# A change to a kernel

A Trainium2 kernel in Tile. Each change is traced through the code before it is run; then its result is given, and at the end why.

## The inputs

From the reference program:

~~~python
D_MODEL = 1024
BATCH = 1
SEQ = 512
DEPTH = 1
CONV_CH = 512
CONV_GROUPS = 8
CONV_K = 3
N_HEADS = 8
N_KV_GROUPS = 2
HEADS_PER_GROUP = N_HEADS // N_KV_GROUPS
HEAD_DIM = 64
ATTN_WIDTH = N_HEADS * HEAD_DIM
KV_WIDTH = N_KV_GROUPS * HEAD_DIM
MIX_WIDTH = CONV_CH + ATTN_WIDTH
ROPE_THETA = 500000.0
ROT_DIM = HEAD_DIM // 4
CMP_BLOCK = 32
CMP_STRIDE = 16
CMP_HIDDEN = 256
SLC_BLOCK = 64
SLC_TOP_N = 16
WINDOW = 512
Q_BLOCK = 128
D_FF = 2816
MACARON_W = 0.5
N_MOD = 9
IN_WIDTH = 3 * CONV_CH + ATTN_WIDTH + 6 * KV_WIDTH + 3 * N_HEADS
EPS = 1e-6
NEG = -1e30
BIG = 1e9
kernel_name = "hymba_conv_nsa_macaron_adaln"
_drawn_inputs = setup_inputs
def setup_inputs(seed: int = 0) -> dict:
    key = jax.random.key(seed)
    ks = jax.random.split(key, 32)
    f32 = jnp.float32
    def nrm(k, shape, s):
        return jax.random.normal(k, shape, f32) * s
    def gain(k, shape):
        return 1.0 + 0.02 * jax.random.normal(k, shape, f32)
    L, D = DEPTH, D_MODEL
    return {
        "x": nrm(ks[0], (BATCH, SEQ, D), 1.0),
        "c": nrm(ks[1], (BATCH, D), 1.0),
        "positions": jnp.tile(jnp.arange(SEQ, dtype=jnp.int32)[None, :], (BATCH, 1)),
        "w_ada": nrm(ks[2], (L, D, N_MOD * D), 0.5 * D ** -0.5),
        "b_ada": nrm(ks[3], (L, N_MOD * D), 0.1),
        "g_ffn1": gain(ks[4], (L, D)),
        "w1_gate": nrm(ks[5], (L, D, D_FF), D ** -0.5),
        "w1_up": nrm(ks[6], (L, D, D_FF), D ** -0.5),
        "w1_down": nrm(ks[7], (L, D_FF, D), D_FF ** -0.5),
        "g_mix": gain(ks[8], (L, D)),
        "w_in": nrm(ks[9], (L, D, IN_WIDTH), D ** -0.5),
        "conv_w": nrm(ks[10], (L, CONV_K, CONV_CH), CONV_K ** -0.5),
        "cmp_pos_k": nrm(ks[11], (L, CMP_BLOCK, HEAD_DIM), 0.5),
        "cmp_pos_v": nrm(ks[12], (L, CMP_BLOCK, HEAD_DIM), 0.5),
        "w_cmpk1": nrm(ks[13], (L, CMP_BLOCK * HEAD_DIM, CMP_HIDDEN), (CMP_BLOCK * HEAD_DIM) ** -0.5),
        "w_cmpk2": nrm(ks[14], (L, CMP_HIDDEN, HEAD_DIM), CMP_HIDDEN ** -0.5),
        "w_cmpv1": nrm(ks[15], (L, CMP_BLOCK * HEAD_DIM, CMP_HIDDEN), (CMP_BLOCK * HEAD_DIM) ** -0.5),
        "w_cmpv2": nrm(ks[16], (L, CMP_HIDDEN, HEAD_DIM), CMP_HIDDEN ** -0.5),
        "g_out_conv": gain(ks[17], (L, CONV_CH)),
        "g_out_attn": gain(ks[18], (L, ATTN_WIDTH)),
        "w_out": nrm(ks[19], (L, MIX_WIDTH, D), MIX_WIDTH ** -0.5),
        "g_ffn2": gain(ks[20], (L, D)),
        "w2_gate": nrm(ks[21], (L, D, D_FF), D ** -0.5),
        "w2_up": nrm(ks[22], (L, D, D_FF), D ** -0.5),
        "w2_down": nrm(ks[23], (L, D_FF, D), D_FF ** -0.5),
        "g_final": gain(ks[24], (D,)),
    }
def setup_inputs(seed=0):
    import zlib
    import numpy as np
    out = dict(_drawn_inputs(seed))
    spreads = {}
    factors = {'g_ffn1': 8.0,
     'g_mix': 6.878,
     'cmp_pos_k': 4.955,
     'g_out_conv': 64.0,
     'g_out_attn': 64.0,
     'g_ffn2': 23.005,
     'g_final': 8.067,
     'cmp_pos_v': 5.009}
    for name, (base, spread) in spreads.items():
        noise = np.random.default_rng([zlib.crc32(name.encode()), seed]).standard_normal(out[name].shape)
        drawn = base * np.exp(spread * noise) if base else spread * noise
        out[name] = __import__('jax').numpy.asarray(drawn.astype(out[name].dtype))
    for name, factor in factors.items():
        out[name] = (out[name] * factor).astype(out[name].dtype)
    return out
~~~

## The kernel

This version passes the check below. Parts that the changes do not touch are left out, as marked.

~~~python
import heapq
import math
from contextlib import ExitStack
import numpy as np
import concourse.bass as bass
import concourse.tile as tile
from concourse import mybir
from concourse._compat import with_exitstack
F32 = mybir.dt.float32
F32R = mybir.dt.float32r
BF16 = mybir.dt.bfloat16
I32 = mybir.dt.int32
AF = mybir.ActivationFunctionType
OP = mybir.AluOpType
AX = mybir.AxisListType
PSUM = bass.MemoryType.PSUM
P = 128
T = 512
D = 1024
DK = D // P
F = 2816
FK = F // P
FH = FK // 2
NB = T // P
HD = 64
NPAIR = 4
SCALE = HD ** -0.5
EPS = 1e-6
NEG = -1e30
NC_CMP = 31
UNIT = 1024
GRP = 3
DEBUG = False
TAU0, TAU = 9.0, 9.8
MAGIC = 1.5 * 2.0 ** 23
PI2_1 = 6.28125
PI2_2 = round((2 * math.pi - PI2_1) * 2 ** 21) / 2 ** 21
PI2_3 = 2 * math.pi - PI2_1 - PI2_2
_COLS = {}
_at = 0
for _n, _w in (("c", 8), ("b", 72), ("g1", 8), ("gm", 8), ("g2", 8), ("gf", 8), ("gc", 4), ("ga", 4),
               ("cw", 12), ("pk", 32), ("pv", 32), ("w2k", 128), ("w2v", 128)):
    _COLS[_n] = (_at, _w)
    _at += _w
N_COLS = _at
_CON = {}
_at = 0
for _n, _w in (("ident", 128), ("rot", 128), ("mask", 128), ("valid", 128), ("blk", 2), ("one", 1),
               ("freq", 1), ("sgn", 1), ("isrot", 1), ("eps", 1), ("halfpi", 1)):
    _CON[_n] = (_at, _w)
    _at += _w
N_CON = _at
class Flow:
    def __init__(self):
        self.now, self.n, self.q, self.inside = 0.0, 0, [], False
    def at(self, delay, f, *args):
        self.n += 1
        heapq.heappush(self.q, (self.now + delay, self.n, f, args))
    def chain(self, *steps):
        (delay, f), rest = steps[0], steps[1:]
        def go():
            f()
            if rest:
                self.chain(*rest)
        self.at(delay, go)
    def tick(self, cost):
        self.now += cost
        if not self.inside:
            self.run(self.now)
    def run(self, until):
        self.inside = True
        while self.q and self.q[0][0] <= until:
            t, _, f, args = heapq.heappop(self.q)
            self.now = max(self.now, t)
            f(*args)
            until = max(until, self.now) if until < 1e9 else until
        self.inside = False
    def finish(self):
        self.run(1e12)
@with_exitstack
def tile_hymba_layer(ctx: ExitStack, tc: tile.TileContext, xT, pos, cols_d, con_d, wa0, wa1, f1a, f1b, f1d,
                     wia, wib, wiv, wc1, woa, wob, f2a, f2b, f2d, out):
    nc = tc.nc
    pass
    const = ctx.enter_context(tc.tile_pool(name="const", bufs=1))
    wp = ctx.enter_context(tc.tile_pool(name="wp", bufs=4))
    hp = ctx.enter_context(tc.tile_pool(name="hp", bufs=1))
    sp = ctx.enter_context(tc.tile_pool(name="sp", bufs=2))
    ps = ctx.enter_context(tc.tile_pool(name="ps", bufs=1, space=PSUM))
    flow = Flow()
    FULL = slice(0, T)
    HALVES = (slice(0, T // 2), slice(T // 2, T))
    def bank(i, shape=(P, T)):
        return ps.tile(list(shape), F32, name=f"b{i}")
    def mm(o, lhsT, rhs, start, stop):
        n = rhs.free_size()
        nc.tensor.matmul(o, lhsT, rhs, start=start, stop=stop)
        flow.tick(max(n / 2400, 0.085) if lhsT.dtype != F32 else max(n / 600, 0.2))
    def mm3(o, w, x_, start, stop):
        n = x_[0].free_size()
        nc.tensor.matmul(o, w[0], x_[0], start=start, stop=False)
        nc.tensor.matmul(o, w[0], x_[1], start=False, stop=False)
        nc.tensor.matmul(o, w[1], x_[0], start=False, stop=stop)
        flow.tick(3 * max(n / 2400, 0.09))
    def transpose(o, i, ident):
        nc.tensor.transpose(o, i, ident)
        flow.tick(0.109)
    class Weights:
        def __init__(self, units):
            self.units, self.raw, self.tiles = units, {}, {}
            self.loaded = self.made = self.used = self.freed = 0
            self.ahead = 3
        def load(self):
            src, n = self.units[self.loaded][0], self.units[self.loaded][0].shape[-1]
            w = wp.tile([P, UNIT], F32, name="raw")
            nc.sync.dma_start(w[:, :n], src)
            self.raw[self.loaded] = w
            self.loaded += 1
        def make(self):
            src, eng = self.units[self.made]
            n = src.shape[-1]
            w = self.raw.pop(self.made)
            hi = wp.tile([P, UNIT], F32R, name="whi")
            lo = wp.tile([P, UNIT], F32R, name="wlo")
            nc.scalar.activation(hi[:, :n], w[:, :n], AF.Copy)
            eng.tensor_sub(lo[:, :n], w[:, :n], hi[:, :n].bitcast(F32))
            self.tiles[self.made] = (hi, lo)
            self.made += 1
        def pump(self):
            while self.made < min(self.freed + 4, self.used + self.ahead, len(self.units)):
                if self.loaded <= self.made:
                    self.load()
                self.make()
            while self.loaded < min(self.made + 4, len(self.units)):
                self.load()
        def next(self, keep=False):
            if not keep:
                self.freed = self.used
            i = self.used
            self.used += 1
            self.pump()
            return self.tiles[i]
        def free(self, n):
            self.freed += n
            self.pump()
    DV, PO = nc.vector, nc.gpsimd
    def ffn_units(wa, wb, wd, first):
        u = [(wa[d], first) for d in range(DK)]
        u += [(wb[f - GRP, i], DV) for f in range(GRP, FH) for i in range(2)]
        u += [(wd[0, n], DV) for n in range(FH)]
        u += [(wb[f - GRP, i], DV) for f in range(FH, FK) for i in range(2)]
        return u + [(wd[1, n], DV) for n in range(FH)]
    FILL = ["cv", "q2", "ck"] + [f"c{n}" for n in range(5)] + ["q3"] + [f"c{n}" for n in range(5, 12)]
    mix_units = [(wia[d], PO if d > 3 else DV) for d in range(DK)] + [(wiv[u], PO) for u in range(3)]
    for f in FILL:
        if f in ("cv", "ck"):
            mix_units += [(wc1[int(f == "cv"), u], PO) for u in range(4)]
        else:
            mix_units += [(wib[int(f[1:]) - 2 if f[0] == "q" else 2 + int(f[1:])], PO)]
    mix_units += [(woa[k], PO) for k in range(DK)] + [(wob[d], DV) for d in range(3)]
    W = Weights(ffn_units(f1a, f1b, f1d, PO) + mix_units + ffn_units(f2a, f2b, f2d, DV))
    col = const.tile([P, N_COLS], F32, name="col")
    con = const.tile([P, N_CON], F32, name="con")
    nc.sync.dma_start(col, cols_d)
    x = [const.tile([P, T], F32, name=f"x{d}") for d in range(DK)]
    for d in range(DK):
        (nc.scalar if d % 2 else nc.sync).dma_start(x[d], xT[d])
        if d == 0:
            nc.scalar.dma_start(con, con_d)
    def cv(n, i=0, w=1):
        a = _COLS[n][0] + i
        return col[:, a:a + w]
    def kv(n, i=0, w=None):
        a, full = _CON[n]
        return con[:, a + i:a + i + (full if w is None else w)]
    def split(src, hi, lo):
        nc.scalar.activation(hi, src, AF.Copy)
        nc.vector.tensor_sub(lo, src, hi.bitcast(F32))
    def rsqrt(v, y, u):
        n = 3
        guess = float(0x5f3759df - (n << 23) - (1 << 31))
        nc.vector.tensor_scalar(y.bitcast(I32), v.bitcast(I32), -0.5, guess, op0=OP.mult, op1=OP.add)
        for i in range(n):
            s = -0.125 * (-2.0) ** i
            nc.vector.scalar_tensor_tensor(u, y, 1.0 / (s * s), y, op0=OP.mult, op1=OP.mult)
            nc.vector.tensor_mul(u, u, v)
            nc.vector.scalar_tensor_tensor(y, u, 3.0, y, op0=OP.subtract, op1=OP.mult)
    cact = const.tile([P, DK], F32, name="cact")
    nc.scalar.activation(cact, cv("c", 0, 8), AF.Silu)
    mod = const.tile([P, 9, DK], F32, name="mod")
    am = const.tile([P, 3, DK], F32, name="am")
    gb = const.tile([P, DK], F32, name="gb")
    nc.vector.scalar_tensor_tensor(gb, cv("b", 8, 8), 1.0, cv("g1", 0, 8), op0=OP.add, op1=OP.mult)
    g8 = {0: "g1", 1: "gm", 2: "g2"}
    class Norm:
        def __init__(self, banks):
            self.s = sp.tile([P, T], F32, name="ssum", bufs=1)
            self.banks, self.rb, self.first = banks, {}, set()
        def add(self, d, ts):
            q = sp.tile([P, T], F32, name="sq")
            new = ts.start not in self.first
            self.first.add(ts.start)
            if ts == FULL:
                self.first |= {h.start for h in HALVES}
            o = self.s if new else q
            nc.scalar.activation(o[:, ts], x[d][:, ts], AF.Square)
            if not new:
                nc.vector.tensor_add(self.s[:, ts], self.s[:, ts], q[:, ts])
        def stats(self, i, ts):
            nb = (ts.stop - ts.start) // P
            self.b = bank(self.banks[i])
            v = sp.tile([P, 3, NB], F32, name="rstd")
            for t in range(nb):
                mm(self.b[:, t:t + 1], self.s[:, ts.start + t * P:ts.start + (t + 1) * P], kv("one"), True, True)
            nc.vector.tensor_scalar(v[:, 0, :nb], self.b[:, :nb], 1.0 / D, EPS, op0=OP.mult, op1=OP.add)
            rsqrt(v[:, 0, :nb], v[:, 1, :nb], v[:, 2, :nb])
            self.r = v
        def rows(self, i, ts):
            nb = (ts.stop - ts.start) // P
            for t in range(nb):
                transpose(self.b[:, t * P:(t + 1) * P], self.r[:, 1, t:t + 1].to_broadcast([P, P]), kv("ident"))
            self.rb[i] = self.b[:, :nb * P]
    hhi, hlo = {}, {}
    def build_h(s, d, ts, rb, between=lambda: None):
        if ts.start == 0:
            hhi[d] = hp.tile([P, T], F32R, name=f"hhi{d}")
            hlo[d] = hp.tile([P, T], F32R, name=f"hlo{d}")
        t = sp.tile([P, T], F32, name="tmp", bufs=3)[:, :ts.stop - ts.start]
        nc.vector.scalar_tensor_tensor(t, x[d][:, ts], am[:, s, d:d + 1], rb, op0=OP.mult, op1=OP.mult)
        sh = mod[:, 3 * s, d:d + 1]
        nc.scalar.activation(hhi[d][:, ts], t, AF.Identity, bias=sh)
        between()
        nc.vector.scalar_tensor_tensor(hlo[d][:, ts], t, sh, hhi[d][:, ts].bitcast(F32), op0=OP.add, op1=OP.subtract)
    def cols(w, j, n=P):
        return w[0][:, j * n:(j + 1) * n], w[1][:, j * n:(j + 1) * n]
    def h_of(d, ts=FULL):
        return hhi[d][:, ts], hlo[d][:, ts]
    def residual(d, a, gate, ts=FULL):
        nc.vector.scalar_tensor_tensor(x[d][:, ts], a[:, ts], gate, x[d][:, ts], op0=OP.mult, op1=OP.add)
    def in_halves(parts, norm):
        for i, ts in enumerate(HALVES):
            for d, f in parts:
                f(ts)
                norm.add(d, ts)
            flow.chain((1.7, lambda i=i, ts=ts: norm.stats(i, ts)), (3.2, lambda i=i, ts=ts: norm.rows(i, ts)))
    def first_group(s, norm):
        order = [(0, 0), (0, 1), (0, 2), (0, 3), (1, 0), (1, 1), (0, 4), (1, 2), (0, 5), (1, 3), (0, 6), (1, 4),
                 (0, 7), (1, 5), (1, 6), (1, 7)]
        accs, ws, built = {}, {}, 0
        for n, (i, d) in enumerate(order):
            while i not in norm.rb:
                assert flow.q
                flow.run(flow.q[0][0])
            while built < min(len(order), n + 3) and order[built][0] in norm.rb:
                j, e = order[built]
                build_h(s, e, HALVES[j], norm.rb[j])
                built += 1
            if i == 0:
                ws[d] = W.next(keep=d > 0)
            ts = HALVES[i]
            for j in range(6):
# ... lines 262 to 267 left out
    def project(a):
        w = W.next()
        for d in range(DK):
            mm3(a, cols(w, d), h_of(d), d == 0, d == DK - 1)
        return a
    def ffn(s, gp, accs, aside=lambda f: None):
        ghi, glo = {}, {}
        turn = [0]
        def acc():
            turn[0] += 1
            return bank((turn[0] - 1) % 6)
        def glu(f, pg, pu):
            sg = gp.tile([P, T], F32, name="sg", bufs=2)
            nc.scalar.activation(sg, pg, AF.Silu)
            g = sp.tile([P, T], F32, name="tmp", bufs=3)
            nc.vector.tensor_mul(g, sg, pu)
            ghi[f] = gp.tile([P, T], F32R, name="ghi", bufs=FH)
            glo[f] = gp.tile([P, T], F32R, name="glo", bufs=FH)
            split(g, ghi[f], glo[f])
        gate = [mod[:, 3 * s + 2, d:d + 1] for d in range(DK)]
        tiles = {}
        def part(half, d, a, ts, keep=False):
            for k in range(FH):
                u, j = divmod(d * FH + k, 8)
                if (half, u) not in tiles:
                    tiles[half, u] = W.next(keep)
                f = half * FH + k
                mm3(a[:, ts], cols(tiles[half, u], j), (ghi[f][:, ts], glo[f][:, ts]), k == 0, k == FH - 1)
            residual(d, a, gate[d], ts)
        for f in range(GRP):
            glu(f, accs[2 * f], accs[2 * f + 1])
        for f in range(GRP, FK):
            if f == FH:
                for d in range(DK):
                    part(0, d, acc(), FULL)
            pg = project(bank(6) if f == GRP else acc())
            pu = project(bank(7) if f == GRP else acc())
            glu(f, pg, pu)
            aside(f)
        norm = Norm((6, 7))
        for d in range(DK - 2):
            part(1, d, bank((d + 4) % 6), FULL)
            norm.add(d, FULL)
        a = {d: bank((d + 4) % 6) for d in (DK - 2, DK - 1)}
        in_halves([(d, lambda ts, d=d: part(1, d, a[d], ts, True)) for d in a], norm)
        return norm
    start = ctx.enter_context(ExitStack())
    ap = start.enter_context(tc.tile_pool(name="ap", bufs=2))
    wf = {}
    def load_first(d):
        wf[d] = ap.tile([P, DK, 2 * P], F32, name="wfirst", bufs=DK)
        nc.sync.dma_start(wf[d], wa0[d])
    norm = Norm((6,))
    for d in range(DK):
        load_first(d)
        if d < 4:
            W.load()
    for d in range(DK):
        norm.add(d, FULL)
    accs = {j: bank(j) for j in range(6)}
    a_of = {}
    def ada_first(d):
        w = wf.pop(d)
        a = ap.tile([P, 4, 2 * P], F32, name="afirst")
        a_of[d] = a
        for k in range(2):
            nc.scalar.activation(a[:, 2 + k], w[:, 6 + k], AF.Copy, scale=cact[:, 6 + k:7 + k])
        for k in range(6):
            o, sc = a[:, k % 2], cact[:, k:k + 1]
            if k < 2:
                nc.vector.tensor_scalar(o, w[:, k], sc, None, op0=OP.mult)
            else:
                nc.vector.scalar_tensor_tensor(o, w[:, k], sc, o, op0=OP.mult, op1=OP.add)
            if k % 2:
                yield
    def modulation(d):
        pc = bank(7, (P, 2))
        for i in range(2):
            for k in range(4):
                mm(pc[:, i:i + 1], a_of[d][:, k, i * P:(i + 1) * P], kv("one"), k == 0, k == 3)
        nc.scalar.activation(am[:, 0, d:d + 1], pc[:, 1:2], AF.Identity, scale=cv("g1", d), bias=gb[:, d:d + 1])
        nc.scalar.activation(mod[:, 0, d:d + 1], pc[:, 0:1], AF.Identity, bias=cv("b", d))
    for _ in ada_first(0):
        pass
    norm.stats(0, FULL)
    norm.rows(0, FULL)
    W.ahead = 1
    W.pump()
    modulation(0)
    for _ in ada_first(1):
        pass
    modulation(1)
    for d in range(DK):
        nxt = iter(ada_first(d + 2) if d + 2 < DK else ())
        build_h(0, d, FULL, norm.rb[0], lambda: next(nxt, None))
        for _ in nxt:
            pass
        w = W.next()
        for j in range(6):
            if j == 3 and d + 2 < DK:
                modulation(d + 2)
            mm3(accs[j], cols(w, j), h_of(d), d == 0, d == DK - 1)
    W.ahead = 3
    start.close()
    order = [2, 4, 3, 5, 7, 6, 8]
    ada_acc = [None]
    aq_exit = ExitStack()
    aq = aq_exit.enter_context(tc.tile_pool(name="aq", bufs=2))
    aw = {}
    AHEAD = 4
    def ada_load(n):
        if n < 7 * DK:
            aw[n] = aq.tile([P, D], F32, name="araw", bufs=AHEAD)
            nc.sync.dma_start(aw[n], wa1[n // DK, n % DK])
    def ada_step(n):
        i, k = divmod(n, DK)
        w = aw.pop(n)
        if k == 0:
            ada_acc[0] = aq.tile([P, D], F32, name="adaacc")
            nc.vector.tensor_scalar(ada_acc[0], w, cact[:, 0:1], None, op0=OP.mult)
        else:
            a = ada_acc[0]
            nc.vector.scalar_tensor_tensor(a, w, cact[:, k:k + 1], a, op0=OP.mult, op1=OP.add)
        ada_load(n + AHEAD)
        if k < DK - 1:
            return
        a, m, pc = ada_acc[0], order[i], bank(7, (P, DK))
        def reduce(d):
            mm(pc[:, d:d + 1], a[:, d * P:(d + 1) * P], kv("one"), True, True)
            if d < DK - 1:
                return
            nc.vector.tensor_add(mod[:, m], pc, cv("b", m * 8, 8))
            s, r = divmod(m, 3)
            if r == 1:
                nc.vector.scalar_tensor_tensor(am[:, s], mod[:, m], 1.0, cv(g8[s], 0, 8), op0=OP.add, op1=OP.mult)
            elif r == 2 and s != 1:
                nc.vector.tensor_scalar(mod[:, m], mod[:, m], 0.5, None, op0=OP.mult)
        for d in range(DK):
            flow.at(14.0 + 1.5 * d, reduce, d)
    ctab = const.tile([P, T], F32, name="ctab")
    stab = const.tile([P, T], F32, name="stab")
    def rope_tables():
        pi = aq.tile([P, T], I32, name="posi", bufs=1)
        nc.sync.dma_start(pi, bass.AP(tensor=pos.tensor, offset=pos.offset, ap=[[0, P], [1, T]]))
        yield
        ang, k, kh = ctab, stab, aq.tile([P, T], F32, name="kh", bufs=1)
# ... lines 414 to 432 left out
        nc.scalar.activation(ctab, ang, AF.Sin, scale=-1.0, bias=kv("halfpi"))
# ... lines 434 to 437 left out
    def aside1(f):
        for n in range((f - GRP) * 3, min((f - GRP) * 3 + 3, 7 * DK)):
            ada_step(n)
        if f >= FH - 3:
            next(tables, None)
    for n in range(AHEAD):
        ada_load(n)
    with tc.tile_pool(name="g0", bufs=1) as gp:
        norm = ffn(0, gp, accs, aside1)
    aq_exit.close()
    with ExitStack() as mixer:
        mx = mixer.enter_context(tc.tile_pool(name="mx", bufs=1))
        pa = mixer.enter_context(tc.tile_pool(name="pa", bufs=1))
        early = ExitStack()
        me = early.enter_context(tc.tile_pool(name="me", bufs=1))
        LO_, HI_ = slice(0, HD), slice(HD, P)
        ident = kv("ident")
        accs = first_group(1, norm)
        identb = mx.tile([P, P], BF16, name="identb")
        maskb = mx.tile([P, P], BF16, name="maskb")
        nc.gpsimd.tensor_copy(identb, ident)
        nc.gpsimd.tensor_copy(maskb, kv("mask"))
        Vh = mx.tile([P, NB, 2, 3 * HD], F32R, name="Vh")
        Vl = mx.tile([P, NB, 2, 3 * HD], F32R, name="Vl")
        for v in (Vh, Vl):
            nc.gpsimd.memset(v[:, :, :, HD:2 * HD].bitcast(F32), 0.0)
        G = mx.tile([P, NB, 24], F32, name="G")
        valid = kv("valid").rearrange("p (t n) -> p t n", t=NB)
        vneg = mx.tile([P, NB, 32], F32, name="vneg")
        nc.gpsimd.tensor_scalar(vneg, valid, 1.0, -NEG, op0=OP.subtract, op1=OP.mult)
        vcb = mx.tile([64, P], F32, name="vcb")
        nc.gpsimd.memset(vcb, 0.0)
        kcst = [mx.tile([P, 32], F32R, name=f"kcst{g}") for g in range(2)]
        kclo = [mx.tile([P, 32], F32R, name=f"kclo{g}") for g in range(2)]
# ... lines 472 to 475 left out
        def aux(shape=(P, T)):
            side[0] += 1
            return bank(4 + side[0] % 2, shape)
        def rope_raw(a):
            r = (me if zp is None else zp).tile([P, T], F32, name="raw_r", bufs=5 if zp is None else 1)
            nc.scalar.activation(r, a, AF.Copy)
            return r
        def rotate(r, then, pool=None):
            o = me.tile([P, T], F32, name="kc") if pool else pa.tile([P, T], F32, name="rope", bufs=2)
            nc.gpsimd.tensor_mul(o, r, ctab)
            def go():
                pr = aux()
                mm(pr, kv("rot"), r, True, True)
                t = sp.tile([P, T], F32, name="tmp", bufs=3)
                nc.vector.tensor_mul(t, pr, stab)
                nc.vector.tensor_add(o, o, t)
                then(o)
            return go
        def keys(src, st, lo):
            for g, h in enumerate((LO_, HI_)):
                nc.scalar.activation(st[g][LO_], src[h], AF.Copy)
                nc.scalar.activation(st[g][HI_], src[h], AF.Copy)
                nc.vector.tensor_sub(lo[g][h], src[h], st[g][h].bitcast(F32))
        K, Q = {}, {}
        def key_stack(b):
            def then(o):
                st = [mx.tile([P, T], F32R, name=f"ks{b}{g}") for g in range(2)]
                lo = mx.tile([P, T], F32R, name=f"kl{b}")
                keys(o, st, (lo, lo))
                K[b] = (st, lo)
            return then
        def query_stack(c):
            def then(o):
                Q[c] = []
                for g, (h, other) in enumerate(((LO_, HI_), (HI_, LO_))):
                    q = mx.tile([P, T], F32R, name=f"qs{g}", bufs=3)
                    nc.scalar.activation(q[h], o[h], AF.Copy)
                    nc.vector.tensor_sub(q[other], o[h], q[h].bitcast(F32))
                    Q[c].append(q)
            return then
        def blocks(src, pn, eng):
            b = me.tile([P, 16, 2, 32], F32, name="blk")
# ... lines 518 to 527 left out
            hi = me.tile([P, 16, 64], F32R, name="blkh")
            lo = me.tile([P, 16, 64], F32R, name="blkl")
            split(b.rearrange("p a g n -> p a (g n)"), hi, lo)
            return hi, lo
        def hidden(parts, o, then):
# ... lines 533 to 539 left out
            th = me.tile([64, 256], F32, name="th")
            nc.scalar.activation(th, o, AF.Tanh, scale=0.5)
            nc.vector.tensor_scalar(th, th, 0.5, 0.5, op0=OP.mult, op1=OP.add)
            h = me.tile([64, 256], F32, name="hid")
            nc.vector.tensor_mul(h, o, th)
            hT = me.tile([P, 2, 64], F32, name="hT")
            def turned():
                pt = aux((P, 2, 64))
                for j in range(2):
                    transpose(pt[:, j], h[:, j * P:(j + 1) * P], ident[:64, :64])
                nc.vector.tensor_copy(hT, pt)
# ... lines 551 to 553 left out
        def values_done(hT):
            pv = aux()
            for j in range(2):
                mm(pv[:64, :HD], hT[:, j], w2v[:, j], j == 0, j == 1)
            for g in range(2):
                nc.vector.tensor_copy(vcb[g * 32:(g + 1) * 32, g * HD:(g + 1) * HD], pv[g * 32:(g + 1) * 32, :HD])
        def keys_done(hT):
            pk = aux()
            for g in range(2):
                for j in range(2):
                    mm(pk[g * HD:(g + 1) * HD, :32], w2k[:, j], hT[:, j, g * 32:(g + 1) * 32], j == 0, j == 1)
            keys(pk[:, :32], kcst, kclo)
# ... lines 566 to 571 left out
        def rest_kw():
            rotate(r_kw, key_stack(1))()
            flow.at(2.0, rest_kc)
        def rest_kc():
            def done(o):
                kb["o"] = o
            rotate(r_kc, done, me)()
            flow.at(2.0, lambda: rotate(r_q1, query_stack(1))())
        flow.at(6.5, rest_kw)
        def ends(v, t):
            return bass.AP(tensor=v.tensor, offset=v.offset + t * 6 * HD,
                           ap=[list(v.ap[0]), [3 * HD, 2], [2 * HD, 2], [1, HD]])
# ... lines 584 to 597 left out
        def compressed(c):
# ... lines 599 to 604 left out
            e = pa.tile([P, NB, 2, 32], F32, name="ecmp")
            nc.vector.tensor_add(e, a, vneg[:, :, None, :].to_broadcast([P, NB, 2, 32]))
            m = sp.tile([P, NB, 2], F32, name="mc")
# ... lines 608 to 610 left out
            def scaled():
                nc.vector.tensor_reduce(m, e, axis=AX.X, op=OP.add)
                nc.vector.reciprocal(m, m)
                g0 = bass.AP(tensor=G.tensor, offset=G.offset + 3 * c, ap=[list(G.ap[0]), [24, NB], [12, 2]])
                nc.vector.tensor_mul(m, m, g0)
                nc.vector.tensor_mul(e, e, m[:, :, :, None].to_broadcast([P, NB, 2, 32]))
                nc.gpsimd.tensor_mul(e, e, valid[:, :, None, :].to_broadcast([P, NB, 2, 32]))
            def turned():
                pt = aux()
                for t in range(NB):
                    transpose(pt[:64, t * P:(t + 1) * P], e[:, t].rearrange("p a b -> p (a b)"), ident)
                PcT[c] = pa.tile([64, T], F32, name="PcT", bufs=1)
                nc.scalar.activation(PcT[c], pt[:64], AF.Copy)
            flow.chain((0.8, scaled), (3.2, turned))
        PcT, O, Z, yhi, ylo = {}, {}, {}, {}, {}
        def group_norm(y, gcol, n):
            q = sp.tile([P, T], F32, name="sq")
            nc.scalar.activation(q, y, AF.Square)
            v = sp.tile([P, 3, NB, 2], F32, name="rgn")
            def stats():
                pc = aux((P, NB, 2))
                for t in range(NB):
                    mm(pc[:, t], q[:, t * P:(t + 1) * P], kv("blk"), True, True)
                nc.vector.tensor_scalar(v[:, 0], pc, EPS, None, op0=OP.add)
                rsqrt(v[:, 0], v[:, 1], v[:, 2])
            def rows():
                rx = pa.tile([P, NB, 2, HD], F32, name="rx")
                nc.scalar.activation(rx, v[:, 1, :, :, None].to_broadcast([P, NB, 2, HD]), AF.Copy)
                def go():
                    rb = aux()
                    for t in range(NB):
                        transpose(rb[:, t * P:(t + 1) * P], rx[:, t].rearrange("p a b -> p (a b)"), ident)
                    nc.vector.scalar_tensor_tensor(y, y, gcol, rb, op0=OP.mult, op1=OP.mult)
                    Z[n] = y
                flow.at(0.7, go)
            flow.chain((0.8, stats), (3.0, rows))
        def scores(n):
            c, s, b = n // 4, n // 2 % 2, n % 2
            if DEBUG: print("S", n, flow.now - start_of[0])
            hs = (LO_, HI_)[s]
            (st, lo), q = K[b], Q[c][s]
            m = sp.tile([P, NB], F32, name="mx4")
            su = sp.tile([P, NB], F32, name="su4")
            A, Pr = {}, {}
            low = None
            for t in (3, 2, 1, 0):
                w = (t + 1) * P
                tt = slice(t * P, w)
                if t:
                    low = bank(4 - t)
                A[t] = a = low[:, :w] if t else low[:, 2 * P:3 * P]
                mm(a, q[:, tt], st[s][:, :w], True, False)
                mm(a, q[hs, tt], lo[hs, :w], False, False)
                mm(a[:, t * P:], identb, maskb, False, True)
            for t in (3, 2, 1, 0):
                nc.vector.tensor_reduce(m[:, t:t + 1], A[t], axis=AX.X, op=OP.max)
            nc.vector.tensor_scalar(m, m, -SCALE, None, op0=OP.mult)
            for t in (3, 2, 1, 0):
                Pr[t] = pa.tile([P, (t + 1) * P], F32, name=f"P{t}")
                nc.scalar.activation(Pr[t], A[t], AF.Exp, scale=SCALE, bias=m[:, t:t + 1],
                                     accum_out=su[:, t:t + 1])
            def scaled():
                nc.vector.reciprocal(su, su)
                nc.vector.tensor_mul(su, su, G[:, :, (s * 4 + c) * 3 + 1 + b])
                for t in (3, 2, 1, 0):
                    eng = nc.vector if t == 3 else nc.gpsimd
                    eng.tensor_scalar(Pr[t], Pr[t], su[:, t:t + 1], 0.0, op0=OP.mult, op1=OP.add)
            def turned(kbs):
                pt = aux()
                w = 0
                for k in kbs:
                    for t in range(k, NB):
                        transpose(pt[:, w:w + P], Pr[t][:, k * P:(k + 1) * P], ident)
                        w += P
                ph = pa.tile([P, T], F32R, name="PTh", bufs=3)
                pl = pa.tile([P, T], F32R, name="PTl", bufs=3)
# ... lines 687 to 708 left out
        def close_pair(c):
            mm(O["p", c], vcb, PcT[c], False, True)
            y = zp.tile([P, T], F32, name=f"z{4 + c}")
            nc.scalar.activation(y, O["p", c], AF.Copy)
            group_norm(y, cv("ga", c), 4 + c)
# ... lines 714 to 717 left out
        for f in FILL:
            mmb[0] += 1
            a = bank((7, 0)[mmb[0] % 2])
            if f in ("cv", "ck"):
                hidden(vb["v"] if f == "cv" else kb["k"], a[:64, :256], values_done if f == "cv" else keys_done)
                if f == "cv":
                    while "o" not in kb:
                        flow.run(flow.q[0][0])
                    kb["k"] = blocks(kb["o"], "pk", nc.gpsimd)
                continue
            if f[0] == "q":
                project(a)
                flow.at(1.0, rotate(rope_raw(a), query_stack(int(f[1]))))
                continue
            if zp is None:
                flow.run(flow.now + 4)
                early.close()
                zp = mixer.enter_context(tc.tile_pool(name="zp", bufs=1))
                U = zp.tile([P, T + 2], F32, name="U")
# ... lines 737 to 739 left out
            if i == 0:
                conv["c"] = zp.tile([P, T], F32, name="ccx")
                nc.scalar.activation(conv["c"], a, AF.Copy)
            elif i == 1:
                nc.vector.tensor_mul(U[:, 2:], conv["c"], a)
                conv["v"] = v = zp.tile([P, T], F32, name=f"z{j}")
                nc.vector.tensor_scalar(v, U[:, 0:T], cv("cw", j), None, op0=OP.mult)
                for k in (1, 2):
                    nc.vector.scalar_tensor_tensor(v, U[:, k:k + T], cv("cw", 4 * k + j), v, op0=OP.mult, op1=OP.add)
            else:
                nc.vector.tensor_mul(conv["v"], conv["v"], a)
                group_norm(conv["v"], cv("gc", j), j)
        def operands(n):
            while n not in Z:
                flow.run(flow.q[0][0])
            yhi[n] = hp.tile([P, T], F32R, name=f"hhi{n}")
            ylo[n] = hp.tile([P, T], F32R, name=f"hlo{n}")
            split(Z[n], yhi[n], ylo[n])
        KORD = (0, 1, 2, 4, 5, 6, 7, 3)
        gate = [mod[:, 5, d:d + 1] for d in range(DK)]
        norm = Norm((6, 7))
        if DEBUG: print("fillers end", flow.now - start_of[0], len(flow.q))
        operands(KORD[0])
        operands(KORD[1])
        while 15 not in O:
            flow.run(flow.q[0][0])
        if DEBUG: print("attention end", flow.now - start_of[0], len(flow.q))
        accs = [bank(i) for i in (0, 7, 1, 2, 3)]
        for i, k in enumerate(KORD):
            if i + 2 < DK:
                operands(KORD[i + 2])
            w = W.next()
            for d in range(5):
                mm3(accs[d], cols(w, d), (yhi[k], ylo[k]), i == 0, i == DK - 1)
        flow.finish()
        for d in range(5):
            residual(d, accs[d], gate[d])
            norm.add(d, FULL)
        def mixed(d, a, w, ts):
            for i, k in enumerate(KORD):
                mm3(a[:, ts], cols(w, i), (yhi[k][:, ts], ylo[k][:, ts]), i == 0, i == DK - 1)
            residual(d, a, gate[d], ts)
        mixed(5, bank(0), W.next(), FULL)
        norm.add(5, FULL)
        last = [(6, bank(4), W.next()), (7, bank(5), W.next(keep=True))]
        in_halves([(d, lambda ts, d=d, a=a, w=w: mixed(d, a, w, ts)) for d, a, w in last], norm)
    accs = first_group(2, norm)
    with tc.tile_pool(name="g2", bufs=1) as gp:
        norm = ffn(2, gp, accs)
        flow.finish()
        for i, ts in enumerate(HALVES):
            for d in range(DK):
                o = sp.tile([P, T // 2], F32, name="tmp", bufs=3)
                nc.vector.scalar_tensor_tensor(o, x[d][:, ts], cv("gf", d), norm.rb[i], op0=OP.mult, op1=OP.mult)
                nc.sync.dma_start(out[d][:, ts], o)
def _ffn_layout(wg, wu, wd):
    g = wg.reshape(DK, P, FK, P)
    u = wu.reshape(DK, P, FK, P)
    gu = np.stack([g, u], axis=3)
    first = gu[:, :, :GRP].reshape(DK, P, GRP * 2 * P)
    rest = gu[:, :, GRP:].transpose(2, 3, 1, 0, 4).reshape(FK - GRP, 2, P, DK * P)
    dn = wd.reshape(2, FH, P, DK, P)
    dn = dn.transpose(0, 3, 1, 2, 4).reshape(2, DK * FH // 8, 8, P, P)
    dn = dn.transpose(0, 1, 3, 2, 4).reshape(2, DK * FH // 8, P, 8 * P)
    return first, rest, dn
def _layout(i):
    a = {k: np.asarray(v) for k, v in i.items()}
    r = {}
    r["xT"] = a["x"][0].T.reshape(DK, P, T)
    r["pos"] = a["positions"].reshape(T)
    def vec(v):
        return v.reshape(-1, P).T
    perm = np.concatenate([np.r_[c * HD:(c + 1) * HD, (c + 4) * HD:(c + 5) * HD] for c in range(NPAIR)])
    def pose(p):
        q = p.reshape(16, 2, HD).transpose(2, 1, 0).reshape(HD, 32)
        return np.concatenate([q, q])
    def w2(w):
        return w.reshape(2, P, HD).transpose(1, 0, 2).reshape(P, 2 * HD)
    cw = a["conv_w"][0].reshape(3 * 4, P).T
    r["cols"] = np.concatenate([
        vec(a["c"][0]), vec(a["b_ada"][0]), vec(a["g_ffn1"][0]), vec(a["g_mix"][0]), vec(a["g_ffn2"][0]),
        vec(a["g_final"]), vec(a["g_out_conv"][0]), vec(a["g_out_attn"][0][perm]), cw,
        pose(a["cmp_pos_k"][0]), pose(a["cmp_pos_v"][0]), w2(a["w_cmpk2"][0]), w2(a["w_cmpv2"][0])], axis=1)
    con = np.zeros((P, N_CON), np.float32)
    def put(n, v):
        s, w = _CON[n]
        con[:, s:s + w] = v
    p = np.arange(P)
    put("ident", np.eye(P, dtype=np.float32))
    rot = np.zeros((P, P), np.float32)
    freq = np.zeros((P, 1), np.float32)
    sgn = np.zeros((P, 1), np.float32)
    fr = np.power(np.float32(500000.0), np.float32(-2.0) * np.arange(8, dtype=np.float32) / np.float32(16))
    for b in (0, HD):
        for d in range(8):
            rot[b + d + 8, b + d] = 1.0
            rot[b + d, b + d + 8] = 1.0
            freq[b + d] = freq[b + d + 8] = fr[d]
            sgn[b + d], sgn[b + d + 8] = -1.0, 1.0
    put("rot", rot)
    put("freq", freq)
    put("sgn", sgn)
    put("isrot", np.abs(sgn))
    put("mask", np.where(p[None, :] > p[:, None], np.float32(NEG), np.float32(0)))
    t = (np.arange(NB)[None, :] * P + p[:, None])[:, :, None]
    n = np.arange(32)[None, None, :]
    put("valid", ((n * 16 + 31 <= t) & (n < NC_CMP)).astype(np.float32).reshape(P, NB * 32))
    put("blk", (p[:, None] // HD == np.arange(2)[None, :]).astype(np.float32) / np.float32(HD))
    put("one", 1.0)
    put("eps", EPS)
    put("halfpi", np.float32(math.pi / 2))
    r["con"] = con
    wa = a["w_ada"][0]
    first = wa.reshape(DK, P, 9, DK, P)[:, :, :2]
    r["wa0"] = first.transpose(3, 1, 0, 2, 4).reshape(DK, P, DK, 2 * P)
    r["wa1"] = wa.reshape(DK, P, 9, D)[:, :, [2, 4, 3, 5, 7, 6, 8]].transpose(2, 0, 1, 3)
    r["f1a"], r["f1b"], r["f1d"] = _ffn_layout(a["w1_gate"][0], a["w1_up"][0], a["w1_down"][0])
    r["f2a"], r["f2b"], r["f2d"] = _ffn_layout(a["w2_gate"][0], a["w2_up"][0], a["w2_down"][0])
    wi = a["w_in"][0]
    q0 = 3 * 512
    k0 = q0 + 512
    wq = wi[:, q0:k0][:, perm]
    kcol = {m: wi[:, k0 + j * P:k0 + (j + 1) * P] for j, m in enumerate(("kc", "vc", "ks", "vs", "kw", "vw"))}
    fa = np.concatenate([kcol["ks"], wq[:, :P], kcol["vc"], kcol["kw"], kcol["kc"], wq[:, P:2 * P]], axis=1)
    r["wia"] = fa.reshape(DK, P, 6 * P)
    parts = [wq[:, 2 * P:3 * P], wq[:, 3 * P:]]
    for j in range(4):
        for m in (1, 2, 0):
            parts.append(wi[:, m * 512 + j * P:m * 512 + (j + 1) * P])
    r["wib"] = np.stack([w.reshape(DK, P, P).transpose(1, 0, 2).reshape(P, DK * P) for w in parts])
    wv = np.concatenate([kcol["vs"], kcol["vw"], wi[:, k0 + 6 * P:]], axis=1)
    wv = wv.reshape(DK, P, 280)
    r["wiv"] = np.stack([wv[[u, min(u + 1, DK - 1), min(u + 2, DK - 1)]].transpose(1, 0, 2).reshape(P, 3 * 280)
                         for u in (0, 3, 6)])
    r["wc1"] = np.stack([a[n][0].reshape(4, 4, P, 256).transpose(0, 2, 1, 3).reshape(4, P, 1024)
                         for n in ("w_cmpk1", "w_cmpv1")])
    wo = a["w_out"][0]
    wo = np.concatenate([wo[:512], wo[512:][perm]], axis=0).reshape(DK, P, DK, P)
    wo = wo[[0, 1, 2, 4, 5, 6, 7, 3]]
    r["woa"] = wo[:, :, :5].reshape(DK, P, 5 * P)
    r["wob"] = wo[:, :, 5:].transpose(2, 1, 0, 3).reshape(3, P, D)
    return r
_NAMES = ["xT", "pos", "cols", "con", "wa0", "wa1", "f1a", "f1b", "f1d", "wia", "wib", "wiv", "wc1", "woa", "wob",
          "f2a", "f2b", "f2d"]
def kernel(**inputs):
# ... lines 885 to 891 left out
    for name in _NAMES:
        v = np.ascontiguousarray(laid[name])
        arrays[f"in_{name}_dram"] = v
        args.append(nc.dram_tensor(f"in_{name}_dram", v.shape, _mybir.dt.from_np(v.dtype),
                                   kind="ExternalInput").ap())
    args.append(nc.dram_tensor("out_0_dram", (DK, P, T), F32, kind="ExternalOutput").ap())
# ... lines 898 to 903 left out
~~~

## The check

Each version is built for the chip and then run in the instruction-level simulator with its race detector on. The run must end, and the outputs must be finite and agree with the reference within bounds. A version can fail by a data race, a semaphore race, a deadlock, NaN or inf, wrong values, a read of memory that it has not written, or a refusal by the build. The simulator fills memory that was never written with NaN and refuses most reads of bytes that still belong to an earlier tile. Tile gives a tile its slot at its first write; tiles of one tag take their slots in the order in which the code first writes them, while other ready work may be reordered; a deadlock over slots is found when the kernel is built.

## Change 1, to the kernel above

~~~diff
--- before.py
+++ after.py
@@ -30,7 +30,6 @@
 NC_CMP = 31
 UNIT = 1024
 GRP = 3
-DEBUG = False
 TAU0, TAU = 9.0, 9.8
 MAGIC = 1.5 * 2.0 ** 23
 PI2_1 = 6.28125
@@ -38,14 +37,15 @@
 PI2_3 = 2 * math.pi - PI2_1 - PI2_2
 _COLS = {}
 _at = 0
-for _n, _w in (("c", 8), ("b", 72), ("g1", 8), ("gm", 8), ("g2", 8), ("gf", 8), ("gc", 4), ("ga", 4),
+for _n, _w in (("c", 8), ("g1", 8), ("b", 72), ("gm", 8), ("g2", 8), ("gf", 8), ("gc", 4), ("ga", 4),
                ("cw", 12), ("pk", 32), ("pv", 32), ("w2k", 128), ("w2v", 128)):
     _COLS[_n] = (_at, _w)
     _at += _w
 N_COLS = _at
+SOON = 88
 _CON = {}
 _at = 0
-for _n, _w in (("ident", 128), ("rot", 128), ("mask", 128), ("valid", 128), ("blk", 2), ("one", 1),
+for _n, _w in (("ident", 128), ("one", 1), ("sel", 4), ("rot", 128), ("mask", 128), ("valid", 128), ("blk", 2),
                ("freq", 1), ("sgn", 1), ("isrot", 1), ("eps", 1), ("halfpi", 1)):
     _CON[_n] = (_at, _w)
     _at += _w
@@ -81,7 +81,6 @@
 def tile_hymba_layer(ctx: ExitStack, tc: tile.TileContext, xT, pos, cols_d, con_d, wa0, wa1, f1a, f1b, f1d,
                      wia, wib, wiv, wc1, woa, wob, f2a, f2b, f2d, out):
     nc = tc.nc
-    pass
     const = ctx.enter_context(tc.tile_pool(name="const", bufs=1))
     wp = ctx.enter_context(tc.tile_pool(name="wp", bufs=4))
     hp = ctx.enter_context(tc.tile_pool(name="hp", bufs=1))
@@ -161,12 +160,8 @@
     W = Weights(ffn_units(f1a, f1b, f1d, PO) + mix_units + ffn_units(f2a, f2b, f2d, DV))
     col = const.tile([P, N_COLS], F32, name="col")
     con = const.tile([P, N_CON], F32, name="con")
-    nc.sync.dma_start(col, cols_d)
+    nc.sync.dma_start(col[:, :SOON], cols_d[:, :SOON])
     x = [const.tile([P, T], F32, name=f"x{d}") for d in range(DK)]
-    for d in range(DK):
-        (nc.scalar if d % 2 else nc.sync).dma_start(x[d], xT[d])
-        if d == 0:
-            nc.scalar.dma_start(con, con_d)
     def cv(n, i=0, w=1):
         a = _COLS[n][0] + i
         return col[:, a:a + w]
@@ -208,18 +203,23 @@
                 nc.vector.tensor_add(self.s[:, ts], self.s[:, ts], q[:, ts])
         def stats(self, i, ts):
             nb = (ts.stop - ts.start) // P
-            self.b = bank(self.banks[i])
+            at = 0
+            if i < len(self.banks):
+                self.b = bank(self.banks[i])
+            else:
+                at = ts.start
+            self.at = at
             v = sp.tile([P, 3, NB], F32, name="rstd")
             for t in range(nb):
-                mm(self.b[:, t:t + 1], self.s[:, ts.start + t * P:ts.start + (t + 1) * P], kv("one"), True, True)
-            nc.vector.tensor_scalar(v[:, 0, :nb], self.b[:, :nb], 1.0 / D, EPS, op0=OP.mult, op1=OP.add)
+                mm(self.b[:, at + t:at + t + 1], self.s[:, ts.start + t * P:ts.start + (t + 1) * P], kv("one"), True, True)
+            nc.vector.tensor_scalar(v[:, 0, :nb], self.b[:, at:at + nb], 1.0 / D, EPS, op0=OP.mult, op1=OP.add)
             rsqrt(v[:, 0, :nb], v[:, 1, :nb], v[:, 2, :nb])
             self.r = v
         def rows(self, i, ts):
             nb = (ts.stop - ts.start) // P
             for t in range(nb):
-                transpose(self.b[:, t * P:(t + 1) * P], self.r[:, 1, t:t + 1].to_broadcast([P, P]), kv("ident"))
-            self.rb[i] = self.b[:, :nb * P]
+                transpose(self.b[:, self.at + t * P:self.at + (t + 1) * P], self.r[:, 1, t:t + 1].to_broadcast([P, P]), kv("ident"))
+            self.rb[i] = self.b[:, self.at:self.at + nb * P]
     hhi, hlo = {}, {}
     def build_h(s, d, ts, rb, between=lambda: None):
         if ts.start == 0:
@@ -318,55 +318,60 @@
         wf[d] = ap.tile([P, DK, 2 * P], F32, name="wfirst", bufs=DK)
         nc.sync.dma_start(wf[d], wa0[d])
     norm = Norm((6,))
+    load_first(0)
+    for i, ts in enumerate(HALVES):
+        for d in range(DK):
+            nc.sync.dma_start(x[d][:, ts], xT[d][:, ts])
+        if i == 0:
+            nc.sync.dma_start(con[:, :P + 5], con_d[:, :P + 5])
     for d in range(DK):
-        load_first(d)
         if d < 4:
             W.load()
-    for d in range(DK):
-        norm.add(d, FULL)
-    accs = {j: bank(j) for j in range(6)}
+        if d:
+            load_first(d)
+    nc.sync.dma_start(col[:, SOON:], cols_d[:, SOON:])
+    nc.sync.dma_start(con[:, P + 5:], con_d[:, P + 5:])
     a_of = {}
     def ada_first(d):
         w = wf.pop(d)
-        a = ap.tile([P, 4, 2 * P], F32, name="afirst")
-        a_of[d] = a
+        a_of[d] = a = ap.tile([P, 3, 2 * P], F32, name="afirst")
         for k in range(2):
-            nc.scalar.activation(a[:, 2 + k], w[:, 6 + k], AF.Copy, scale=cact[:, 6 + k:7 + k])
+            nc.scalar.activation(a[:, 1 + k], w[:, 6 + k], AF.Copy, scale=cact[:, 6 + k:7 + k])
+        nc.gpsimd.tensor_add(a[:, 1], a[:, 1], a[:, 2])
         for k in range(6):
-            o, sc = a[:, k % 2], cact[:, k:k + 1]
-            if k < 2:
+            o, sc = a[:, 0], cact[:, k:k + 1]
+            if k < 1:
                 nc.vector.tensor_scalar(o, w[:, k], sc, None, op0=OP.mult)
             else:
                 nc.vector.scalar_tensor_tensor(o, w[:, k], sc, o, op0=OP.mult, op1=OP.add)
-            if k % 2:
-                yield
+        nc.gpsimd.tensor_add(a[:, 0], a[:, 0], a[:, 1])
     def modulation(d):
         pc = bank(7, (P, 2))
         for i in range(2):
-            for k in range(4):
-                mm(pc[:, i:i + 1], a_of[d][:, k, i * P:(i + 1) * P], kv("one"), k == 0, k == 3)
+            mm(pc[:, i:i + 1], a_of[d][:, 0, i * P:(i + 1) * P], kv("one"), True, True)
         nc.scalar.activation(am[:, 0, d:d + 1], pc[:, 1:2], AF.Identity, scale=cv("g1", d), bias=gb[:, d:d + 1])
         nc.scalar.activation(mod[:, 0, d:d + 1], pc[:, 0:1], AF.Identity, bias=cv("b", d))
-    for _ in ada_first(0):
-        pass
-    norm.stats(0, FULL)
-    norm.rows(0, FULL)
+    ada_first(0)
+    for i, ts in enumerate(HALVES):
+        for d in range(DK):
+            norm.add(d, ts)
+        norm.stats(i, ts)
+        norm.rows(i, ts)
+        if i == 0:
+            modulation(0)
     W.ahead = 1
     W.pump()
-    modulation(0)
-    for _ in ada_first(1):
-        pass
-    modulation(1)
+    accs = {j: bank(j) for j in range(6)}
     for d in range(DK):
-        nxt = iter(ada_first(d + 2) if d + 2 < DK else ())
-        build_h(0, d, FULL, norm.rb[0], lambda: next(nxt, None))
-        for _ in nxt:
-            pass
+        if d + 1 < DK:
+            ada_first(d + 1)
         w = W.next()
-        for j in range(6):
-            if j == 3 and d + 2 < DK:
-                modulation(d + 2)
-            mm3(accs[j], cols(w, j), h_of(d), d == 0, d == DK - 1)
+        for i, ts in enumerate(HALVES):
+            build_h(0, d, ts, norm.rb[i])
+            for j in range(6):
+                mm3(accs[j][:, ts], cols(w, j), h_of(d, ts), d == 0 and i == 0, d == DK - 1 and i == 1)
+        if d + 1 < DK:
+            modulation(d + 1)
     W.ahead = 3
     start.close()
     order = [2, 4, 3, 5, 7, 6, 8]
@@ -646,7 +651,6 @@
             flow.chain((0.8, stats), (3.0, rows))
         def scores(n):
             c, s, b = n // 4, n // 2 % 2, n % 2
-            if DEBUG: print("S", n, flow.now - start_of[0])
             hs = (LO_, HI_)[s]
             (st, lo), q = K[b], Q[c][s]
             m = sp.tile([P, NB], F32, name="mx4")
@@ -758,12 +762,10 @@
         KORD = (0, 1, 2, 4, 5, 6, 7, 3)
         gate = [mod[:, 5, d:d + 1] for d in range(DK)]
         norm = Norm((6, 7))
-        if DEBUG: print("fillers end", flow.now - start_of[0], len(flow.q))
         operands(KORD[0])
         operands(KORD[1])
         while 15 not in O:
             flow.run(flow.q[0][0])
-        if DEBUG: print("attention end", flow.now - start_of[0], len(flow.q))
         accs = [bank(i) for i in (0, 7, 1, 2, 3)]
         for i, k in enumerate(KORD):
             if i + 2 < DK:
@@ -817,7 +819,7 @@
         return w.reshape(2, P, HD).transpose(1, 0, 2).reshape(P, 2 * HD)
     cw = a["conv_w"][0].reshape(3 * 4, P).T
     r["cols"] = np.concatenate([
-        vec(a["c"][0]), vec(a["b_ada"][0]), vec(a["g_ffn1"][0]), vec(a["g_mix"][0]), vec(a["g_ffn2"][0]),
+        vec(a["c"][0]), vec(a["g_ffn1"][0]), vec(a["b_ada"][0]), vec(a["g_mix"][0]), vec(a["g_ffn2"][0]),
         vec(a["g_final"]), vec(a["g_out_conv"][0]), vec(a["g_out_attn"][0][perm]), cw,
         pose(a["cmp_pos_k"][0]), pose(a["cmp_pos_v"][0]), w2(a["w_cmpk2"][0]), w2(a["w_cmpv2"][0])], axis=1)
     con = np.zeros((P, N_CON), np.float32)
@@ -846,6 +848,7 @@
     put("valid", ((n * 16 + 31 <= t) & (n < NC_CMP)).astype(np.float32).reshape(P, NB * 32))
     put("blk", (p[:, None] // HD == np.arange(2)[None, :]).astype(np.float32) / np.float32(HD))
     put("one", 1.0)
+    put("sel", (p[:, None] == 32 * np.arange(4)[None, :]).astype(np.float32))
     put("eps", EPS)
     put("halfpi", np.float32(math.pi / 2))
     r["con"] = con
~~~

### Trace

1. The diff, in order.
 - `DEBUG` is removed, with three prints in `scores` and the mixer.
 - `_COLS` puts "g1" before "b", and `SOON = 88` is new.
 - `_CON` moves "one" to second place and adds "sel" (4 columns).
 - The DMA of `col` shrinks to `[:, :SOON]`. The loads of `x` and `con` are removed there and come back later on `nc.sync`, `x` by halves and `con` in two pieces.
 - `Norm.stats` and `rows` take an offset `at`, so bank 6 can hold both halves.
 - `ada_first` loses its yields. `afirst` goes from 4 planes to 3, with two GpSimd adds.
 - `modulation` uses one matmul per column pair of bank 7.
 - The prologue does norm, stats and rows per half. The d loop runs `build_h` and `mm3` per half, with a new start/stop condition on banks 0 to 5.
 - `_layout` swaps `g_ffn1` and `b_ada`, and adds `put("sel", ...)`.

2. Column tables. "c" is 0:8, "g1" 8:16, "b" 16:88, "gm" starts at 88. `r["cols"]` concatenates c, g_ffn1, b_ada, g_mix in that order, so names and bytes agree. Everything read early is `cv("c", 0, 8)`, `cv("b", 8, 8)` = 24:32, `cv("g1", ...)` and `cv("b", d)`: all below 88. "gm" and later are read after the second `col` DMA in the code.

3. Constants. "ident" is 0:128, "one" 128, "sel" 129:133, "rot" 133:261. `P + 5` = 133, so the first piece ends exactly at "rot". `kv("one")` and `kv("ident")` are first read in `norm.stats(0)` and `norm.rows(0)`, after that DMA in the code. The rest arrives through `con[:, P + 5:]`, before the rope tables, mask, valid and blk are read. `put("sel", ...)` gets shape (128, 4) for width 4; no printed line reads it. N_CON goes from 520 to 524: 2080 to 2096 bytes, padded to 2112, a growth of 32 bytes, while `afirst` loses 2 × 1024 bytes in its own pool. The whole sum cannot be formed.

4. Is all of `x` still written? `for i, ts ... for d` issues 16 DMAs of `x[d][:, ts]` from `xT[d][:, ts]`: columns 0:256 then 256:512 for d 0 to 7. Both halves of all eight tiles are covered before `norm.add` reads them. The Trainium skill's DMA page says queue order does not order completion; here Tile generates the waits from the accesses, and no handwritten semaphore was dropped.

5. Could the sync queue stall? Its order is col, wfirst 0, x half 0, con, x half 1, raw 0, raw 1, wfirst 1, raw 2, wfirst 2, raw 3, wfirst 3 to 7, then the two tails. `wfirst` has 8 buffers and `raw` has 4, so none waits for a slot. `W.pump()` with `ahead = 1`: made 0 < min(4, 1), so unit 0 is made from raw 0, then raw 4 is loaded and reuses raw 0's slot after its scalar and GpSimd readers, both emitted earlier. Those readers need raw 0 alone, already ahead on the queue. No cycle.

6. `norm.add` by halves. Half 0, d = 0: start 0 is not in `first`, so Square goes to `s[:, 0:256]`; d = 1 to 7 add `q`. Half 1: start 256 is new, so d = 0 writes `s[:, 256:512]`. `ts == FULL` never holds here. `stats(0)` reads only 0:256. Every byte has its writer.

7. Does `stats(1)` spoil the row broadcast of half 0 in bank 6? `len(banks)` = 1, so i = 1 keeps `self.b` and sets at = 256. The matmuls write columns 256 and 257 with start True. That clears the bank's written-bits, not its data, by the Trainium skill's PSUM page. Columns 0:256 hold finished fp32 transposes and nothing accumulates on them. `rows(1)` then overwrites 256:384 and 384:512 after VectorE has read 256:258, a same-tensor dependency Tile tracks. `rb[1]` is `b[:, 256:512]`. For `Norm((6, 7))`, i is 0 or 1 and at stays 0, as before; the call order of the delayed chain is unchanged there.

8. `ada_first(d)`. ScalarE writes planes 1 and 2 from k = 6, 7; GpSimd adds 2 into 1; VectorE writes plane 0 for k = 0, then accumulates k = 1 to 5; GpSimd adds plane 1 into 0. All eight k are summed, in SBUF, legal for GpSimd. With the yield gone it is a plain function and is called plainly: d = 0 before the loop, d + 1 = 1 to 7 in trips 0 to 6, none in trip 7. `afirst` has two slots; d + 1's is taken after `modulation(d)` is emitted.

9. `modulation`: two matmuls with start True into columns 0 and 1 of bank 7. The second clears column 0's bit but not its value, and ScalarE reads both. Contraction over 128 partitions with "one" completes the sum. `modulation(0)` precedes the loop and `modulation(d + 1)` ends trip d, so `am` and `mod` for d exist before `build_h(0, d, ...)`.

10. `build_h` by halves. `hhi[d]` and `hlo[d]` are made at ts.start 0 and filled 0:256, then 256:512 by the second call. `t` is cut to 256, and `rb[i]` has 2 × 128 = 256 columns, so shapes agree. One tensor input is in PSUM, `x` in SBUF. Later readers of the whole tile find both halves.

11. Is the second half's accumulation started properly? Trip d = 0, i = 0: `start` is True on `accs[j][:, 0:256]`; the first of the three matmuls clears bank j's bits and writes, the other two add. Trip d = 0, i = 1: start False on 256:512. The bits there are clear, so its first matmul overwrites and sets them, and the next two add. Middle trip d = 3: False in both halves, both add. Starting at d = 0, i = 1 with True would be harmful to half 0, and it is not done. Last trip d = 7: stop only at i = 1, which has no effect on the chip. This matches the skill's stated idiom: first_mm on the first matmul in that bank, disjoint columns for the later group.

12. Could the scheduler put half 1's matmul ahead of the start matmul? Both write one tile on TensorE; Tile keeps two TensorE writes of one bank in queue order. Half 1's operand also comes from a later `build_h` on VectorE and ScalarE. No printed line gives the reverse order a cause.

13. Weight slots: `W.next()` at d sets freed = d and used = d + 1; made reaches d + 2 within the four slots of `whi` and `wlo`. Both halves of trip d read `w` before the next call frees it.

14. Remaining: the removed `DEBUG` prints carry no work. Whether an omitted line names `DEBUG` cannot be seen. Bank 6's next tile in `ffn` follows the last `rb` read.

15. Weighing: no fault followed through. The riskiest access is the unstarted write to `accs[j][:, 256:512]`, closed by `d == 0 and i == 0`, whose start clears the whole bank's bits first. A pass is expected; the residue is scheduler order and unseen lines.

Verdict before the run: it passes the check (chance of passing: 85 in 100).

### Result

The version passed the check.

## Why change 1 passed

A near version deadlocked:

~~~text
DeadlockException: Deadlock detected!
Tile b7_305 (needed by I-306, InstMatmult from kernel.py::96) is waiting for a slot of tag 'b7' (without tag= or offset=, a tile's tag is its name) of pool 'ps' (bufs=1); all of that tag's slots are held by b7_213.
Tile afirst_378 (needed by I-379, InstActivation from kernel.py::334) is waiting for a slot of tag 'afirst' (without tag= or offset=, a tile's tag is its name) of pool 'ap' (bufs=2); all of that tag's slots are held by afirst_242, afirst_310.
[cut]
~~~

From that version to this one:

~~~diff
--- before.py
+++ after.py
@@ -204,9 +204,14 @@
         def stats(self, i, ts):
             nb = (ts.stop - ts.start) // P
-            self.b = bank(self.banks[i])
+            at = 0
+            if i < len(self.banks):
+                self.b = bank(self.banks[i])
+            else:
+                at = ts.start
+            self.at = at
             v = sp.tile([P, 3, NB], F32, name="rstd")
             for t in range(nb):
-                mm(self.b[:, t:t + 1], self.s[:, ts.start + t * P:ts.start + (t + 1) * P], kv("one"), True, True)
-            nc.vector.tensor_scalar(v[:, 0, :nb], self.b[:, :nb], 1.0 / D, EPS, op0=OP.mult, op1=OP.add)
+                mm(self.b[:, at + t:at + t + 1], self.s[:, ts.start + t * P:ts.start + (t + 1) * P], kv("one"), True, True)
+            nc.vector.tensor_scalar(v[:, 0, :nb], self.b[:, at:at + nb], 1.0 / D, EPS, op0=OP.mult, op1=OP.add)
             rsqrt(v[:, 0, :nb], v[:, 1, :nb], v[:, 2, :nb])
             self.r = v
@@ -214,6 +219,6 @@
             nb = (ts.stop - ts.start) // P
             for t in range(nb):
-                transpose(self.b[:, t * P:(t + 1) * P], self.r[:, 1, t:t + 1].to_broadcast([P, P]), kv("ident"))
-            self.rb[i] = self.b[:, :nb * P]
+                transpose(self.b[:, self.at + t * P:self.at + (t + 1) * P], self.r[:, 1, t:t + 1].to_broadcast([P, P]), kv("ident"))
+            self.rb[i] = self.b[:, self.at:self.at + nb * P]
     hhi, hlo = {}, {}
     def build_h(s, d, ts, rb, between=lambda: None):
@@ -313,5 +318,5 @@
         wf[d] = ap.tile([P, DK, 2 * P], F32, name="wfirst", bufs=DK)
         nc.sync.dma_start(wf[d], wa0[d])
-    norm = Norm((6, 7))
+    norm = Norm((6,))
     load_first(0)
     for i, ts in enumerate(HALVES):
~~~

The easiest place to break was bank 7. `ps` has `bufs=1` and `bank(i)` names its tile `b{i}`, so bank 7 has one slot. `modulation` takes it anew on each call, once before the d loop and in trips 0 to 6, through `pc = bank(7, (P, 2))`.

In the near version `Norm((6, 7))` made `stats(1)` take bank 7 as well, and `self.rb[1]` stayed there. Its last reader is `build_h(0, 7, HALVES[1], ...)`, which needs `am` and `mod` of column 7, hence `modulation(7)`. `modulation(1)` comes first and could not get the slot while `rb[1]` lived: a cycle. The message shows `b7_305` waiting while `b7_213` holds the tag; likely `modulation(1)` and `stats(1)`. The `afirst` wait follows from it: the pending `modulation(1)` keeps its `afirst` tile, so the third tile called in the d loop finds both slots held.

Here `Norm((6,))` with `if i < len(self.banks)` keeps half 1 in bank 6 from column `at = ts.start` = 256. Bank 7 is then freed after each `modulation`, once ScalarE has read `pc`. Sharing bank 6 is sound: `rb[0]` fills 0:256, nothing accumulates onto it, and the Trainium skill's PSUM page says a starting matmul clears bits, not data. The deciding slot rule comes from the code and the message.

On a chip. No chip run of this version is shown, and a pass in the simulator leaves that open.

The trace in hindsight. The forecast was right. Step 7 came nearest: it followed `stats(1)` into columns 256 and 257 of bank 6 and showed half 0 unharmed. No step asked how long a bank 7 tile lives: step 9 wrote bank 7 without checking its slot, and step 15 named the `accs` write as the riskiest, so the near version's cycle was not closed.

Step 1 is false in "one matmul per column pair of bank 7": the loop issues two, one per column, as step 9 counts.

Step 12 argued the scheduler's order from Tile keeping two TensorE writes of one bank in queue order; the run agrees. Step 14's doubt over an unseen `DEBUG` is settled by the build.

To carry over. When a norm result is split in halves and each half stays in PSUM across a loop, check that no single-slot bank it holds is requested inside that loop by work on which the result's last reader depends.
